# Gated mLSTM and sink-attention block with output projection and layer norm

A Trainium2 kernel in Tile, and a series of changes to it. Each change is traced through the code, then its result is given.

The kernel takes 512 prompt rows and 32 sample rows (T = 544) through input projections, an mLSTM branch, an attention branch with sinks, a gated merge, an output projection and a layer norm. `split` and `hilo` cut fp32 operands into a high and a low F32R part, and TensorE sums hi·hi, hi·lo and lo·hi into PSUM. `paired` forms the output columns two tiles at a time in seven half-products, gathered by the other engines. Side work such as `gates` or `attn_values` consists of generators in `live`, and `tick()` moves each on to its next `yield`. Tile orders conflicting accesses, tiles of one tag share a fixed number of slots (3 for "raw", 2 for "wh", 3 for "ev", 4 for "sm"), and `behind` places side work after a named instruction on the same engine.

## The inputs

The reference program's inputs, by name, type and shape:

~~~text
x_prompt: float32 [1, 512, 2048]
x_sample: float32 [8, 4, 2048]
state_mlstm_C: float32 [8, 4, 512, 512]
state_mlstm_n: float32 [8, 4, 512]
state_mlstm_m: float32 [8, 4]
state_attn_k: float32 [8, 128, 4, 64]
state_attn_v: float32 [8, 128, 4, 64]
w_in: float32 [2048, 18952]
b_igate: float32 [4]
b_fgate: float32 [4]
mlstm_norm_w: float32 [2048]
attn_sinks: float32 [32]
w_proj_m: float32 [2048, 2048]
w_proj_a: float32 [2048, 2048]
w_out: float32 [2048, 2048]
ln_w: float32 [2048]
ln_b: float32 [2048]
~~~

## The kernel

This version passes the check below. Parts that the changes do not touch are left out, as marked.

~~~python
from contextlib import ExitStack, contextmanager, nullcontext
import numpy as np
import concourse.bass as bass
from concourse import mybir
F32 = mybir.dt.float32
F32R = mybir.dt.float32r
AF = mybir.ActivationFunctionType
ALU = mybir.AluOpType
D = 2048
SEQ = 512
NB = 8
NTS = 4
NS = NB * NTS
T = SEQ + NS
HT = T // 2
KT = D // 128
MH = 4
MD = 512
AH = 32
KVH = 4
GRP = 8
HD = 64
QM, KM, VM, OM, ZM, QA, KA, VA_, ZA, GM, GA, GI = (
    0, 2048, 4096, 6144, 8192, 10240, 12288, 12544, 12800, 14848, 16896, 18944)
ALPHA = float(np.float32(2.0 ** 0.25))
EPS = 1e-5
NEG = -1.0e30
MSCALE = float(np.float32(MD ** -0.5))
SLOPES = [float(np.float32(2.0 ** (-8.0 * (h + 1) / AH))) for h in range(AH)]
# ... lines 30 to 56 left out
def build(tc, nc, i, o, dbg=None):
    es = ExitStack()
    with es:
        _build(tc, nc, i, o, es)
def _build(tc, nc, i, o, es):
    PSUM = bass.MemoryType.PSUM
    ALL = slice(0, 128)
    def pool(stack, name, bufs, space=None, side=None):
        kw = {"space": space} if space is not None else {}
        if space is None:
            kw["side"] = side or "right"
            kw["reuse_waits"] = "tile"
        return stack.enter_context(tc.tile_pool(name=name, bufs=bufs, **kw))
    y_p, y_s, C_p, n_p, m_p, kb_p, vb_p, C_s, n_s, m_s, kb_s, vb_s = o
    V, A, G, PE = nc.vector, nc.scalar, nc.gpsimd, nc.tensor
    cst = pool(es, "cst", 1, side="left")
    esL = es.enter_context(ExitStack())
    act = pool(esL, "act", 8, side="left")
    wr = pool(es, "wr", 3)
    wp = pool(es, "wp", 2)
    evp = pool(es, "ev", 3)
    psB = pool(es, "psB", 4, PSUM)
    esP, psA = es.enter_context(ExitStack()), {}
    class Banks:
        def __init__(self, *tiles):
            self.tiles = [t[:] for t in tiles]
        def __getitem__(self, at):
            return self.tiles[at[1]][at[0], at[2]]
        def out(self, dst):
            for f, t in enumerate(self.tiles):
                c = slice(f * HT, f * HT + HT)
                done = A.copy(dst[:, c], t[:, 0:HT])
            return done
    def open_psum(pairs, name="psP"):
        esP.close()
        psA["mm"] = pool(esP, name, pairs, PSUM)
        if pairs == 3:
            psA["sum"] = pool(esP, "psS", 1, PSUM)
# ... lines 95 to 97 left out
    def nm(s):
        count[0] += 1
        return f"{s}_{count[0]}"
    def sm():
        return psB.tile([128, 512], F32, tag="sm", name=nm("sm"))
    def ev(n=T):
        return evp.tile([128, n], F32, tag="ev", name=nm("ev"))
    def r32(ap):
        return ap.bitcast(F32)
    def two(ap):
        return ap.rearrange("p (a b) -> p a b", a=2)
    def blk(ap, n=4):
        return ap.rearrange("p (b x) -> p b x", b=n)
    live = []
    def spawn(g):
        live.append(g)
    state = {}
    def tick():
        for g in list(live):
            if next(g, StopIteration) is StopIteration:
                live.remove(g)
    def drain():
        while live:
            tick()
    cc = cst.tile([128, C_Q], F32, name="cc")
    nc.sync.dma_start(cc[:, C_ID:C_ID + 128], i["consts"][:, C_ID:C_ID + 128])
    ident = cc[:, C_ID:C_ID + 128]
    wn = cst.tile([128, 16], F32, name="wn")
    bi = cst.tile([4, 2], F32, name="bi")
    m0t = cst.tile([4, NB], F32, name="m0t")
    m0 = m0t[:]
    sinkb = cst.tile([128, AH], F32, name="sinkb")
    nsinkb = cst.tile([128, AH], F32, name="nsinkb")
    sinkc = cst.tile([128, 1], F32, name="sinkc")
    mh = cst.tile([128, 8], F32, name="mh")
    ones_r = cst.tile([128, 2], F32R, name="ones_r")
    colT1 = cst.tile([128, 5, 4, 4], F32, name="colT1")
    colT2 = cst.tile([128, 5, 3, 4], F32, name="colT2")
    nM = cst.tile([4, T], F32, name="nM")
    dcb = cst.tile([128, MH, NB], F32, name="dcb")
    dcc = cst.tile([8, MH], F32, name="dcc")
    m8r = cst.tile([128, 8], F32R, name="m8r")
    colW = cst.tile([128, 2, 4], F32, name="colW")
    d_brm = dr.tile([16, 128, T], F32, name="d_brm")
    d_bra = dr.tile([16, 128, T], F32, name="d_bra")
    d_qa = dr.tile([16, 128, NS], F32, name="d_qa")
    d_ka = dr.tile([2, 128, T], F32, name="d_ka")
    d_vr = dr.tile([T, 256], F32, name="d_vr")
    d_ks = dr.tile([NS, 256], F32, name="d_ks")
    d_q = dr.tile([16, 128, T], F32, name="d_q")
    d_k = dr.tile([16, 128, T], F32, name="d_k")
    d_v = dr.tile([16, 128, T], F32, name="d_v")
    d_g = dr.tile([16, 128, T], F32, name="d_g")
    d_sgm = dr.tile([16, 128, T], F32, name="d_sgm")
    d_sga = dr.tile([16, 128, T], F32, name="d_sga")
    d_t = dr.tile([16, 128, T], F32, name="d_t")
    d_y = dr.tile([16, 128, T], F32, name="d_y")
    d_n3 = dr.tile([8, 128, HT], F32, name="d_n3")
    d_s4 = dr.tile([8, 128, HT], F32, name="d_s4")
    def kview(name):
        return i[name].rearrange("(kt p) c -> p kt c", p=128)
    win = kview("w_in")
    def load_half(wv, c0, half):
        raw = wr.tile([128, 8, 128], F32, tag="raw", name=nm("raw"))
        state["load"] = nc.sync.dma_start(raw[:], wv[:, half * 8:half * 8 + 8, c0:c0 + 128])
        return raw
    def split(raw, p=None, tags=("wh", "wl")):
        p = p or wp
        wh = p.tile([128, 8, 128], F32R, tag=tags[0], name=nm("wh"))
        wl = p.tile([128, 8, 128], F32R, tag=tags[1], name=nm("wl"))
        state["wh"] = A.copy(wh[:], raw[:])
        state["wl"] = V.tensor_tensor(out=wl[:], in0=raw[:], in1=r32(wh[:]), op=ALU.subtract)
        return wh, wl
    @contextmanager
    def behind(*what):
        with ExitStack() as st:
            for w in what:
                st.enter_context(tc.issue_after(state[w].ins))
            yield
    def held(g):
        while True:
            with behind("wh", "wl"):
                if next(g, StopIteration) is StopIteration:
                    return
            yield
    def products(ps, half, wh, wl, xh, xl, cols, every=8):
        for kk in range(8):
            k = half * 8 + kk
            for n, (a, b) in enumerate(((wh, xh), (wh, xl), (wl, xh))):
                for f, c, w in cols:
                    PE.matmul(ps[ALL, f, 0:w], a[:, kk], b(k, c, w),
                              start=(k == 0 and n == 0), stop=(k == 15 and n == 2))
            if (k + 1) % every == 0:
                tick()
    EVEN = ((0, 0, 272), (1, 272, 272))
    def bank():
        return psA["mm"].tile([128, 512], F32, tag="bank", name=nm("bank"))
    def spare():
        return psA["sum"].tile([128, 512], F32, tag="sum", name=nm("sum"))
    def mm(last=None):
        return Banks(bank(), (last or bank)())
    def gemm(wv, c0, xh, xl, cols=EVEN, raws=(None, None), every=8, prio=0, before=None, last=None):
        ps = mm(last)
        for half in range(2):
# ... lines 202 to 211 left out
    def pv(ps, r=ALL):
        return ps[r, :, :272]
    def psamp(ps, r=ALL):
        return ps[r, 1, 240:272]
    def hilo(src, hi, lo, eng=None):
        A.copy(hi, src)
        (eng or V).tensor_tensor(out=lo, in0=src, in1=r32(hi), op=ALU.subtract)
    def act_tiles(p, s):
        return [p.tile([128, 4, T], F32R, tag="act", name=nm(s)) for _ in range(4)]
    def whole(tiles):
        return lambda k, c, w: tiles[k // 4][:, k % 4, c:c + w]
    def quad(p, s):
        return [p.tile([128, 8, HT], F32R, tag="act", name=nm(s + n)) for n in "hl"]
    a11, a21 = quad(act, "a11"), quad(act, "a21")
    xk2 = [[act.tile([128, 4, T], F32R, tag="act", name=nm("xk2")) for _ in range(2)] for _ in range(2)]
    def xview(p):
        def of(k, c, w):
            if k < 8:
                return (a11, a21)[c // HT][p][:, k, c % HT:c % HT + w]
            return xk2[p][k // 4 - 2][:, k % 4, c:c + w]
        return of
# ... lines 233 to 242 left out
    def t5(dt=F32, n=T):
        return t544.tile([128, n], dt, tag="t544", name=nm("t"))
# ... lines 245 to 285 left out
    def gates_half(ps, half):
        raw = wr.tile([128, 8, 128], F32, tag="raw", name=nm("graw"))
        nc.sync.dma_start(raw[:, :, 0:8], win[:, half * 8:half * 8 + 8, GI:GI + 8])
        wa = wp.tile([128, 8, 128], F32R, tag="wh", name=nm("wga"))
        wb = wp.tile([128, 8, 128], F32R, tag="wl", name=nm("wgb"))
# ... lines 291 to 298 left out
        for kk in range(8):
            k = half * 8 + kk
            for n, (a, b) in enumerate(((wa, xh), (wb, xl))):
                for f, c, w in EVEN:
                    PE.matmul(ps[f][:, :w], a[:, kk], b(k, c, w),
                              start=(k == 0 and n == 0), stop=(k == 15 and n == 1))
    def gates(ps):
        def row(n=T):
            return t5(n=n)[:4]
        def b48(ap):
            return ap.rearrange("p (b t) -> p b t", t=NTS)
        def bc4(ap):
            return ap.unsqueeze(2).to_broadcast([4, NB, NTS])
        ig, fg, u, u2 = row(), row(), row(), row()
        for f in range(2):
            c = slice(f * HT, f * HT + HT)
            A.copy(u[:, c], ps[f][64:68, :HT])
            A.copy(u2[:, c], ps[f][96:100, :HT])
            V.scalar_tensor_tensor(ig[:, c], ps[f][0:4, :HT], bi[:, 0:1], u[:, c], op0=ALU.add, op1=ALU.add)
            V.scalar_tensor_tensor(fg[:, c], ps[f][32:36, :HT], 0.0, u2[:, c], op0=ALU.add, op1=ALU.add)
        V.tensor_scalar(fg, fg, bi[:, 1:2], None, op0=ALU.add)
        for _ in range(8):
            yield
        e_ = row()
        A.activation(e_, fg, AF.Abs)
        A.activation(e_, e_, AF.Exp, scale=-1.0)
        yield
        dd, s, s2, p, lf = row(), u, u2, row(), row()
        V.tensor_scalar(dd, e_, 2.0, None, op0=ALU.add)
        V.reciprocal(dd, dd)
        V.tensor_tensor(out=s, in0=e_, in1=dd, op=ALU.mult)
        V.tensor_tensor(out=s2, in0=s, in1=s, op=ALU.mult)
        yield
# ... lines 332 to 334 left out
        V.scalar_tensor_tensor(p, p, 1.0, s, op0=ALU.add, op1=ALU.mult)
        V.tensor_scalar(lf, fg, 0.0, None, op0=ALU.min)
        V.scalar_tensor_tensor(lf, p, -2.0, lf, op0=ALU.mult, op1=ALU.add)
        yield
# ... lines 339 to 343 left out
        ap, d0 = lf, row()
        V.tensor_tensor(out=ap, in0=ig, in1=c, op=ALU.subtract)
        G.memset(d0, 0.0)
        V.tensor_copy(d0[:, 128:SEQ:128], c[:, 127:SEQ - 1:128])
# ... lines 348 to 363 left out
        def bc128(r, n):
            return r.unsqueeze(2).to_broadcast([4, n, 128])
# ... lines 366 to 373 left out
        V.tensor_tensor(out=b48(wl_[:, SEQ:T]), in0=b48(ap[:, SEQ:T]), in1=bc4(nMs), op=ALU.add)
        it, dc = am[:, 0:NS], am[:, NS:NS + NB]
        V.tensor_tensor(out=b48(it), in0=b48(nM[:, SEQ:T]), in1=bc4(m0), op=ALU.add)
        V.tensor_tensor(out=dc, in0=m0, in1=nMs, op=ALU.add)
# ... lines 378 to 385 left out
        V.tensor_copy(T1[96:100, 0:128], A3)
        reps = []
        for src in (T2, T1, T2):
            rep = t5(n=128)
            if reps:
                V.tensor_copy(rep[:].rearrange("p (b r t) -> p b r t", b=NB, r=4),
                              src[:, SEQ:T].rearrange("p (b t) -> p b t", t=NTS).unsqueeze(2).to_broadcast([128, NB, 4, NTS]))
            else:
                V.tensor_copy(rep[:].rearrange("p (r t) -> p r t", r=4),
                              src[:, SEQ:T].unsqueeze(1).to_broadcast([128, 4, NS]))
            reps.append(rep)
        for _ in range(10):
            yield
        for src, rep, dst, m in ((T2, reps[0], colT2, 3), (T1, reps[1], colT1, 4)):
            pt, pt2 = sm(), sm()
            for b in range(4):
                PE.transpose(pt[:, b * 128:b * 128 + 128], src[:, b * 128:b * 128 + 128], ident)
            PE.transpose(pt2[:, 0:128], rep[:], ident)
            if src is T2:
                PE.transpose(pt2[:, 128:256], reps[2][:], ident)
                V.tensor_copy(colW[:, 0], pt2[:, 192:196])
                V.tensor_scalar(colW[:, 1], pt2[:, 192:196], cc[:, C_R + 10:C_R + 11], None, op0=ALU.mult)
            V.tensor_copy(dst[:, 0:4], pt[:].rearrange("p (b d x) -> p b d x", b=4, d=4)[:, :, 0:m, 0:4])
            V.tensor_copy(dst[:, 4], pt2[:, 0:128].rearrange("p (d x) -> p d x", d=4)[:, 0:m, 0:4])
        pd = sm()
        for h in range(MH):
            PE.matmul(pd[:, h * 8:h * 8 + 8], cc[0:4, C_ID + h:C_ID + h + 1].to_broadcast([4, 128]), dc,
                      start=True, stop=True)
        V.tensor_copy(dcb[:].rearrange("p h b -> p (h b)"), pd[:, 0:32])
        pd2 = sm()
        PE.transpose(pd2[:8, 0:4], dc, ident[:4, :4])
        V.tensor_copy(dcc[:], pd2[:8, 0:4])
    def attn_values(kk, vt):
        yield
        yield
        pt, pt2 = sm(), sm()
        for b in range(4):
            PE.transpose(pt[:, b * 128:b * 128 + 128], vt[:, b * 128:b * 128 + 128], ident)
        PE.transpose(pt2[:32, 0:128], vt[:, SEQ:T], ident)
        cs = slice(kk * 128, kk * 128 + 128)
        vr, vs = ev(512), ev(128)
        A.copy(vr[:], pt[:])
        V.tensor_copy(vs[:32], pt2[:32, 0:128])
        nc.sync.dma_start(d_vr[0:SEQ, cs].rearrange("(b p) c -> p b c", p=128), blk(vr[:]))
        nc.sync.dma_start(d_vr[SEQ:T, cs], vs[:32])
        nc.sync.dma_start(vb_p[0].rearrange("t k d -> t (k d)")[:, cs], vr[:, 384:512])
    def attn_keys(kk, kt):
        nc.sync.dma_start(d_ka[kk], kt[:])
        yield
# ... lines 435 to 444 left out
    def x_sums():
        for ch in range(4):
            ks_ = slice(ch * 2, ch * 2 + 2)
            r11, r21, r22 = (tx.tile([128, 2, HT], F32, tag="tx", name=nm("tx")) for _ in range(3))
# ... lines 449 to 462 left out
    def last_sum(s4):
        for ch in range(4):
            ks_ = slice(ch * 2, ch * 2 + 2)
            r12, r2 = (tx.tile([128, 2, HT], F32, tag="tx", name=nm("tx"))[:] for _ in range(2))
            k0 = (ch * 2) % 4
            h12, l12 = (r32(xk2[p][ch // 2][:, k0:k0 + 2, 0:HT]) for p in range(2))
            V.tensor_tensor(out=r12, in0=h12, in1=l12, op=ALU.add)
            V.tensor_tensor(out=r2, in0=r32(n2[0][:, ks_]), in1=r32(n2[1][:, ks_]), op=ALU.add)
            V.tensor_tensor(out=r12, in0=r12, in1=r2, op=ALU.subtract)
            hilo(r12, s4[0][:, ks_], s4[1][:, ks_])
            yield
    def ahead_of_sums():
        return tc.high_priority(offset=150)
    def gates_between(half):
        with ahead_of_sums():
            gates_half(gates_ps, half)
# ... lines 479 to 502 left out
    def quarter(t):
        return lambda p, k: t[p][:, k]
    def side_by_side(c):
        return lambda p, k: xk2[p][k // 4][:, k % 4, c:c + HT]
    XS = [quarter(a11), quarter(s1), quarter(n2), side_by_side(0), quarter(n3), quarter(s4), side_by_side(HT)]
    BANK = [0, 1, 2, 0, 2, 1, 2]
    def raw2():
        return wr2.tile([128, 8, 128], F32, tag="raw2", name=nm("raw2"))
    def load_a(w):
        w["b11"], w["b12"] = (load_half(w["wv"], c0, 0) for c0 in (w["cA"], w["cB"]))
    def load_b(w):
        for n, c0 in (("b22", w["cB"]), ("b21", w["cA"])):
            w[n] = raw2()
            state["load"] = nc.sync.dma_start(w[n][:], w["wv"][:, 8:16, c0:c0 + 128])
    def prepare(w, n):
        def add(out, a, b):
            if w.get("acc") and out == a and n != 2:
                G.dma_start(out=w[out][:], in_=w[b][:], accum_op=ALU.add)
            else:
                V.tensor_tensor(out=w[out][:], in0=w[a][:], in1=w[b][:], op=ALU.add)
# ... lines 523 to 543 left out
    def gather(w, n):
        A0, D0, B0 = (w["bank", b][:, :HT] if ("bank", b) in w else None for b in range(3))
        sc = w["scale"]
        if n == 0:
            w["p1"] = pe_.tile([128, HT], F32, tag="p1", name=nm("p1"))
# ... lines 549 to 568 left out
    AHEAD = 400
    def paired(work, first=iter(()), early=False):
        steps = [(w, n) for w in work for n in range(7)]
        ready = 0
        load_a(work[0])
        load_b(work[0])
        for at, (w, n) in enumerate(steps):
            while ready < min(at + 3, len(steps)):
                with tc.high_priority(offset=AHEAD), (behind("wh", "wl") if at == 0 else nullcontext()):
                    prepare(*steps[ready])
                ready += 1
            if early and at == 0:
                next(first)
            p = at // 7 + 1
            if n == 4 and "fetch" in w:
                w["fetch"]()
            if p < len(work):
                if n == 3:
                    load_a(work[p])
                elif n == 4:
                    load_b(work[p])
            half_product(w, n)
            with tc.high_priority(offset=AHEAD):
                gather(w, n)
            next(first, None)
            if n == 6:
                w["end"](w["O1"], w["O2"])
            tick()
    esB = ExitStack()
    bp = {}
    def open_attention():
        for name, bufs in (("b1", 1), ("bs", 2), ("bt", 1), ("bq", 2), ("bm", 2)):
            bp[name] = pool(esB, name, bufs)
    def btile(p, shape, tag, dt=F32):
        return bp[p].tile(shape, dt, tag=tag, name=nm(tag))
    def scores_tile():
        return btile("bs", [128, 4, 256], "s")
    def kv_head(kvh):
# ... lines 607 to 614 left out
        VA = btile("b1", [128, 4, 128], "VA", F32R)
# ... lines 616 to 683 left out
    def until(cond):
        while not cond():
            tick()
# ... lines 687 to 726 left out
    def sample_attention():
        t1, t2 = pool(esT, "t1", 1), pool(esT, "t2", 1)
        gas = t1.tile([128, 16, NS], F32, name="gas")
        qraw = t1.tile([128, 2, GRP, NS], F32, name="qraw")
        qas = t1.tile([128, 2, NB, GRP, NTS], F32, name="qas")
        kas = t1.tile([128, 2, NS], F32, name="kas")
        vas = t1.tile([32, 256], F32, name="vas")
# ... lines 734 to 741 left out
        kb = t1.tile([128, NB, 256], F32, name="kb")
        vb = t1.tile([128, NB, 256], F32, name="vb")
        nc.sync.dma_start(kb[:], i["state_attn_k"].rearrange("b t k d -> t b (k d)"))
        nc.sync.dma_start(vb[:], i["state_attn_v"].rearrange("b t k d -> t b (k d)"))
        E = t1.tile([128, NB, 132], F32, name="E")
        En = t1.tile([128, NB, NS], F32, name="En")
        G.memset(En[:], 0.0)
        st = t1.tile([128, 4, NB], F32, name="sast")
# ... lines 750 to 753 left out
        def keysT(b2_):
            kTs = []
            for bb in range(2):
                pk = sm()
                for kk in range(2):
                    PE.transpose(pk[:, kk * 128:kk * 128 + 128], kb[:, b2_ * 2 + bb, kk * 128:kk * 128 + 128], ident)
                kT = t1.tile([128, 2, 128], F32, tag=f"kT{bb}", name=nm("kT"))
                A.copy(kT[:].rearrange("p a b -> p (a b)"), pk[:, 0:256])
                kTs.append(kT)
            return kTs
# ... lines 764 to 784 left out
        V.tensor_scalar(st[:, 0], st[:, 0], sinkc[:], -1.0, op0=ALU.max, op1=ALU.mult)
        for b in range(NB):
            A.activation(E[:, b], E[:, b], AF.Exp, bias=st[:, 0, b:b + 1], accum_out=st[:, 1, b:b + 1])
            if b % 2:
# ... lines 789 to 791 left out
        V.tensor_tensor(out=st[:, 1], in0=st[:, 1], in1=st[:, 2], op=ALU.add)
        V.reciprocal(st[:, 1], st[:, 1])
        for b in range(NB):
            V.tensor_scalar(En[:, b, b * 4:b * 4 + 4], E[:, b, 128:132], st[:, 1, b:b + 1], None, op0=ALU.mult)
            A.activation(E[:, b, 0:128], E[:, b, 0:128], AF.Copy, scale=st[:, 1, b:b + 1])
            if b % 2:
                yield
        for _ in range(3):
            yield
        po = sm()
        for b in range(NB):
            if b % 2 == 0:
                PTs = []
                for bb in range(2):
                    pt = sm()
                    PE.transpose(pt[:, 0:128], E[:, b + bb, 0:128], ident)
                    PE.transpose(pt[:32, 128:256], En[:, b + bb], ident)
                    p_, t_ = (t1, "kT") if b % 4 else (t2, "PT")
                    PT = p_.tile([128, 2, 128], F32, tag=f"{t_}{bb}", name=nm("PT"))[:].rearrange("p a b -> p (a b)")
                    A.copy(PT[:, 0:128], pt[:, 0:128])
                    V.tensor_copy(PT[:32, 128:256], pt[:32, 128:256])
                    PTs.append(PT)
                yield
                yield
            PT = PTs[b % 2]
            for kvh in range(KVH):
                dst = po[(kvh % 2) * 64:(kvh % 2) * 64 + 64, (kvh // 2) * 256 + b * 32:(kvh // 2) * 256 + b * 32 + 32]
                tp = (0, (kvh % 2) * 64)
                PE.matmul(dst, vb[:, b, kvh * 64:kvh * 64 + 64], PT[:, kvh * 32:kvh * 32 + 32], start=True, stop=False, tile_position=tp)
                PE.matmul(dst, vas[:, kvh * 64:kvh * 64 + 64], PT[:32, 128 + kvh * 32:160 + kvh * 32], start=False, stop=True, tile_position=tp)
        for kvh in range(KVH):
            src = po[(kvh % 2) * 64:(kvh % 2) * 64 + 64, (kvh // 2) * 256:(kvh // 2) * 256 + 256].rearrange(
                "p (b g t) -> p g b t", b=NB, g=GRP)
            for a in range(2):
                gv = gas[a * 64:a * 64 + 64, kvh * 4:kvh * 4 + 4].rearrange("p k (b t) -> p k b t", t=NTS)
                V.tensor_tensor(out=gv, in0=src[:, a::2], in1=gv, op=ALU.mult)
        nc.sync.dma_start(d_bra[:, :, SEQ:T].rearrange("k p t -> p k t"), gas[:])
    def layernorm_rows(n, den, em, parts, hn, w):
        s = w.tile([128, 16], F32, tag="lns", name=nm("lns"))[:n]
        st = w.tile([128, 2, 6], F32, tag="lnst", name=nm("lnst"))[:n]
        V.scalar_tensor_tensor(s[:, 0:1], den, -1.0, em, op0=ALU.mult, op1=ALU.max)
        V.tensor_tensor(out=s[:, 0:1], in0=den, in1=s[:, 0:1], op=ALU.max)
        V.reciprocal(s[:, 0:1], s[:, 0:1])
        for n_, part in enumerate(parts):
            V.bn_stats(st[:, n_], part)
        V.bn_aggr(s[:, 2:4], st[:, 0:len(parts)])
        V.scalar_tensor_tensor(s[:, 4:5], s[:, 3:4], s[:, 0:1], s[:, 0:1], op0=ALU.mult, op1=ALU.mult)
        V.tensor_scalar(s[:, 4:5], s[:, 4:5], EPS, None, op0=ALU.add)
# ... lines 840 to 849 left out
    def open_samples():
        for name, bufs in (("s1p", 1), ("sC", 2), ("sw", 2)):
            sp[name] = pool(esS, name, bufs)
    def st1(shape, tag, dt=F32, p="s1p"):
        return sp[p].tile(shape, dt, tag=tag, name=nm(tag))
    def w512():
        return sp["sw"].tile([128, 512], F32, tag="w", name=nm("w"))
    def load_C(h, s, c):
        ct = sp["sC"].tile([128, 4, 512], F32, tag="C", name=nm("C"))
        nc.sync.dma_start(ct[:], i["state_mlstm_C"][s::2, h, c * 128:c * 128 + 128, :].rearrange("b p v -> p b v"))
        return ct
    def by_part(ap):
        return ap.rearrange("p c (b r t) -> p (c b) r t", b=NB, r=4)
    def four_parts(src):
        rep = st1([128, 4, 128], "rep")
        G.tensor_copy(by_part(rep[:]), src[:].rearrange("p c (b t) -> p (c b) t", t=NTS).unsqueeze(2)
                      .to_broadcast([128, 4 * NB, 4, NTS]))
        return rep
    def rows_of_parts(out, hi, ps, at, scales):
        low = st1([128, 512], "rep")
        A.activation(hi[:], ps[:], AF.Copy, scale=scales[0])
        A.activation(low[:], ps[:], AF.Copy, scale=scales[1])
        V.scalar_tensor_tensor(out[:], r32(hi[:]), cc[:, at:at + 1], low[:], op0=ALU.mult, op1=ALU.add)
# ... lines 873 to 951 left out
    def sample_head(h):
# ... lines 953 to 956 left out
        def store():
            with tc.issue_after(state["load"].ins):
                for dst, src in stores:
                    nc.sync.dma_start(dst, src)
            stores.clear()
        for s in range(2):
            Ab = st1([128, 512], "Ab", F32R)
            G.tensor_scalar(Ab[:], r32(r["kA"][:]), cc[:, C_R + 8 + s:C_R + 9 + s], None, op0=ALU.mult)
            for c in range(4):
# ... lines 966 to 978 left out
                if (s, c) == (0, 0):
                    pC = r["sum"] = psA["sum"].tile([128, 512], F32, tag="sum", name=nm("sum"))
# ... lines 981 to 1001 left out
    def samples():
# ... lines 1003 to 1012 left out
        for k in range(PF):
            st = pf.tile([128, T], F32, tag="pf", name=nm("pf"))
            nc.sync.dma_start(st[:], d_bra[k])
            ahead.append(st)
    def to(dst, ct):
        return lambda o: nc.sync.dma_start(dst[ct], o[:])
    def end_store(dA, ctA, dB, ctB):
        def end(o1, o2):
            nc.sync.dma_start(dA[ctA], o1[:])
            nc.sync.dma_start(dB[ctB], o2[:])
        return end
    def end_oz(k):
        def end(o, z_):
            sg = st1([128, T], "sz", p="pz")
            A.activation(sg[:], z_[:], AF.Sigmoid)
            A.activation(o[:], o[:], AF.Sigmoid)
            V.scalar_tensor_tensor(sg[:], z_[:], wn[:, k:k + 1], sg[:], op0=ALU.mult, op1=ALU.mult)
            G.tensor_tensor(out=sg[:], in0=sg[:], in1=o[:], op=ALU.mult)
            nc.sync.dma_start(d_g[k], sg[:])
        return end
    def end_gates(dA, ctA, dB, ctB):
        def end(o1, o2):
            for d_, ct, o_ in ((dA, ctA, o1), (dB, ctB, o2)):
                A.activation(o_[:], o_[:], AF.Sigmoid)
                nc.sync.dma_start(d_[ct], o_[:])
        return end
    def pair(cA, cB, end, scale=1.0):
        return dict(wv=win, cA=cA, cB=cB, scale=scale, end=end)
    def after(end, done):
        def both(o1, o2):
            end(o1, o2)
            done()
        return both
    def vkq(h):
        for c0, d_, sc in ((VM, d_v, 1.0), (KM, d_k, 1.0), (QM, d_q, MSCALE)):
            for c in (0, 2):
                k = h * 4 + c
                e = end_store(d_, k, d_, k + 1)
                if c == 2 and d_ is d_q:
                    e = after(e, lambda: chain_.extend((h,) if h < MH - 1 else (h, None)))
                yield pair(c0 + k * 128, c0 + k * 128 + 128, e, sc)
    def oz(h):
        for c in range(4):
            k = h * 4 + c
            e = end_oz(k)
            yield pair(OM + k * 128, ZM + k * 128, after(e, lambda: gated.append(h)) if c == 3 else e)
    merge_gates = [pair(GA + ct * 128, GM + ct * 128, end_gates(d_sga, ct, d_sgm, ct)) for ct in range(16)]
    fill = merge_gates[:7] + [w for h in range(2) for w in vkq(h)]
    work = [fill.pop(0) for _ in range(3)]
    n_fill = len(fill)
    for k in range(16):
        work.append(pair(QA + k * 128, ZA + k * 128, end_qz(k)))
        while len(fill) > n_fill * (15 - k) // 16:
            work.append(fill.pop(0))
    for w in work:
        w["acc"] = True
    for part, h in ((oz, 0), (oz, 1), (vkq, 2), (vkq, 3), (oz, 2), (oz, 3)):
        work += part(h)
    work += merge_gates[7:]
    last = last_sum(s4)
    spawn(gates_)
    def then_attentions():
        while any(g.__name__ in ("attn_values", "attn_keys") for g in live):
            yield
        for src, dst in ((d_ks, kb_s), (d_vr[SEQ:T], vb_s)):
            nc.sync.dma_start(dst[:, 124:128].rearrange("b t k d -> b t (k d)"), src.rearrange("(b t) c -> b t c", t=NTS))
        yield from attentions()
    spawn(then_attentions())
    spawn(samples())
    def behind_keys(g):
        while True:
            with behind("out"):
                if next(g, StopIteration) is StopIteration:
                    return
            yield
# ... lines 1088 to 1093 left out
        def steps():
            for k in range(KT):
                if k < len(ahead):
                    st = ahead[k]
                else:
                    st = tmp(k)
                    nc.sync.dma_start(st[:], src[k])
                hilo(st[:], hs[k // 4][:, k % 4], los[k // 4][:, k % 4])
                yield
# ... lines 1103 to 1116 left out
    def t5(dt=F32):
        return t544.tile([128, 512], dt, tag="t544", name=nm("t"))
    def f5(dt=F32):
        return wA2.tile([128, 512], dt, tag="f5", name=nm("f"))
    vh = wA1.tile([128, 4, 2, 258], F32R, name="vh")
    vl = wA1.tile([128, 4, 2, 258], F32R, name="vl")
    ph = wA1.tile([128, 1280], F32R, name="ph")
    pl = wA1.tile([128, 1280], F32R, name="pl")
    dm = wA1.tile([128, 1280], F32, name="dm")
    npc = wA1.tile([128, 16], F32, name="npc")
    G.memset(r32(vh[:, :, :, 256:258]), 1.0)
    G.memset(r32(vl[:, :, :, 256:258]), 0.0)
    POFF = [0, 512, 896, 1152]
    def values(h, c, vt):
        pt = sm()
        for b in range(4):
            PE.transpose(pt[:, b * 128:b * 128 + 128], vt[:, b * 128:b * 128 + 128], ident)
        dst = (ALL, slice(None), c // 2, slice((c % 2) * 128, (c % 2) * 128 + 128))
        hilo(blk(pt[:]), vh[dst], vl[dst])
        yield
    def keys(h, c, kt):
# ... lines 1138 to 1143 left out
        kwh = wA2.tile([128, 512], F32R, tag="kwh", name=nm("kwh"))
        kwl = wA2.tile([128, 512], F32R, tag="kwl", name=nm("kwl"))
# ... lines 1146 to 1207 left out
    def load4(d_, h):
        out = []
        for c in range(4):
            t_ = t5()
            nc.sync.dma_start(t_[:], d_[h * 4 + c][:, 0:SEQ])
            out.append(t_)
        return out
# ... lines 1215 to 1248 left out
    def finish_n():
        pt = sm()
        PE.transpose(pt[:16, 0:128], npc[:], ident)
        nrow = f5()
        V.tensor_copy(nrow[:16, 0:128], pt[:16, 0:128])
        nc.sync.dma_start(n_p[0].rearrange("h (c p) -> (h c) p", p=128), nrow[:16, 0:128])
    def c5t():
        return c5.tile([128, T], F32, tag="c5", name=nm("c5"))
# ... lines 1257 to 1259 left out
    def fr():
        return late["fr"].tile([128, 2, HT], F32, tag="fr", name=nm("fr"))
    def fetched(srcs):
        out = []
        with behind("load"):
            for src in srcs:
                st = fr()
                nc.sync.dma_start(st[:], src.rearrange("k p t -> p k t"))
                out.append(st[:])
        return out
    def quarters(k):
        return fetched([d_brm[k0 + k:k0 + k + 2, :, c:c + HT] for k0, c in ((0, 0), (0, HT), (8, HT), (8, 0))])
    def chunks_of(src):
        return fetched([src[k:k + 2] for k in range(0, 8, 2)])
    def first_forms(f11, f1, f2, f12):
        nxt = quarters(0)
        for _ in range(3):
            yield
        for k in range(0, 8, 2):
            for _ in range(2):
                yield
            ks = slice(k, k + 2)
            r11, r21, r22, r12 = nxt
            with behind("wh", "wl"):
                V.tensor_tensor(out=r22, in0=r22, in1=r21, op=ALU.subtract)
                G.tensor_tensor(out=r21, in0=r21, in1=r11, op=ALU.add)
                nc.sync.dma_start(d_n3[ks].rearrange("k p t -> p k t"), r21)
                hilo(r11, f11[0][:, ks], f11[1][:, ks])
            yield
            with behind("wh", "wl"):
                V.tensor_tensor(out=r11, in0=r11, in1=r22, op=ALU.subtract)
                hilo(r22, f1[0][:, ks], f1[1][:, ks])
            yield
            with behind("wh", "wl"):
                hilo(r12, f12[0][:, ks], f12[1][:, ks])
                G.tensor_tensor(out=r12, in0=r12, in1=r11, op=ALU.subtract)
                nc.sync.dma_start(d_s4[ks].rearrange("k p t -> p k t"), r12)
            yield
            with behind("wh", "wl"):
                hilo(r11, f2[0][:, ks], f2[1][:, ks])
            if k < 6:
                nxt = quarters(k + 2)
            for _ in range(2):
                yield
    def split_form(f, raws, sign=1.0, pool_=False):
        with behind("wh", "wl"):
            for n, raw in enumerate(raws):
                hi, lo = f[0][:, n * 2:n * 2 + 2], f[1][:, n * 2:n * 2 + 2]
                A.activation(hi, raw, AF.Copy, scale=sign)
                if pool_:
                    G.tensor_tensor(out=lo, in0=raw, in1=r32(hi), op=ALU.subtract)
                else:
                    V.scalar_tensor_tensor(lo, raw, sign, r32(hi), op0=ALU.mult, op1=ALU.subtract)
    def beside_merge(f3, f4, f22):
        split_form(f3, chunks_of(d_n3), -1.0)
        raws = chunks_of(d_s4)
        yield
        yield
        split_form(f4, raws)
        raws = chunks_of(d_brm[8:16, :, HT:T])
        yield
        yield
        split_form(f22, raws, pool_=True)
        for _ in range(46):
            yield
        for q in range(4):
            yh_.append(act3.tile([128, 4, T], F32R, tag="act", name=nm("yh")))
            yl_.append(act3.tile([128, 4, T], F32R, tag="act", name=nm("yl")))
            for ct in range(q * 4, min(q * 4 + 4, 14)):
                st = c5t()
                nc.gpsimd.dma_start(st[:], d_y[ct])
                hilo(st[:], yh_[q][:, ct % 4], yl_[q][:, ct % 4])
            yield
    def merged(p):
        w = dict(wv=wm, cA=p * 256, cB=p * 256 + 128, scale=1.0, acc=True)
        def fetch():
            w["in"] = []
            for d_ in (d_sgm, d_t):
                for ct in (2 * p, 2 * p + 1):
                    st = fr()[:].rearrange("p a b -> p (a b)")
                    nc.sync.dma_start(st, d_[ct])
                    w["in"].append(st)
        def end(o1, o2):
            g1, g2, t1_, t2_ = w["in"]
            for ct, o, g, t_ in ((2 * p, o1, g1, t1_), (2 * p + 1, o2, g2, t2_)):
                V.tensor_tensor(out=g, in0=o[:], in1=g, op=ALU.mult)
                V.tensor_tensor(out=g, in0=g, in1=t_, op=ALU.add)
                if p < 7:
                    nc.sync.dma_start(d_y[ct], g)
                else:
                    late[ct] = g
        w.update(fetch=fetch, end=end)
        return w
    for ct in range(16):
        sg = c5t()
        nc.sync.dma_start(sg[:], d_sga[ct])
        ps = gemm(wa_, ct * 128, bah, bal, every=2, prio=150 if "fr" in late else 0)
        with tc.high_priority(offset=AHEAD):
            for f in range(2):
                c = slice(f * HT, f * HT + HT)
                V.tensor_tensor(out=sg[:, c], in0=ps[ALL, f, 0:HT], in1=sg[:, c], op=ALU.mult)
        nc.sync.dma_start(d_t[ct], sg[:])
        if "fr" not in late and (not live or ct == 15):
            drain()
            esA.close()
            act3 = pool(esE, "act3", 8)
            late["fr"] = pool(esR, "fr", 4)
            wr2 = pool(esR, "wr2b", 3)
            pe_ = pool(esR, "peb", 1)
            f11, f1, f2, f12 = (quad(act3, n_) for n_ in ("f11", "f1", "f2", "f12"))
            spawn(first_forms(f11, f1, f2, f12))
    drain()
    f3, f4, f22 = (quad(act, n_) for n_ in ("f3", "f4", "f22"))
    XS = [quarter(f) for f in (f11, f1, f2, f12, f3, f4, f22)]
    with tc.manual_schedule(engines={PE.engine}):
        yh_, yl_ = [], []
        paired([merged(p) for p in range(8)], beside_merge(f3, f4, f22), early=True)
    wo_raw = [load_half(wo, 0, 0), load_half(wo, 128, 0), load_half(wo, 0, 1)]
    yh, yl = whole(yh_), whole(yl_)
    for ct in (14, 15):
        hilo(late[ct], yh_[3][:, ct % 4], yl_[3][:, ct % 4])
    esR.close()
    esL.close()
    esD = ExitStack()
    d1 = pool(esD, "d1", 1)
    z = d1.tile([128, 4, D], F32, name="z")
    lw = d1.tile([128, D], F32, name="lw")
    lb = d1.tile([128, D], F32, name="lb")
    zs, lwq, lbq = (d1.tile([128, 512], F32, name=nm("zs"))[:] for _ in range(3))
    stt = d1.tile([128, 5, 4, 6], F32, name="stt")
    mv = d1.tile([128, 5, 4], F32, name="mv")
    wD = pool(esD, "wD", 1)
    ys_rows = y_s.rearrange("b t d -> (b t) d")
    xrows = i["x_prompt"][0].rearrange("(t p) d -> p t d", p=128)
    def load_rows(q):
        r, cs = slice(q * 32, q * 32 + 32), slice(q * 512, q * 512 + 512)
        nc.sync.dma_start(z[:, :, cs], xrows[:, :, cs])
        nc.sync.dma_start(zs[r], xs_src[:, cs])
    cq = d1.tile([128, 128], F32, name="cq")
    def load_ln():
        nc.sync.dma_start(cq[:], i["consts"][:, C_Q:C_Q + 128])
        nc.sync.dma_start(lw[:], i["ln_w"].partition_broadcast(128))
        nc.sync.dma_start(lb[:], i["ln_b"].partition_broadcast(128))
        for q in range(4):
            r, cs = slice(q * 32, q * 32 + 32), slice(q * 512, q * 512 + 512)
            nc.sync.dma_start(lwq[r], i["ln_w"][cs].partition_broadcast(32))
            nc.sync.dma_start(lbq[r], i["ln_b"][cs].partition_broadcast(32))
    CUT = ((0, 0, 256), (1, 256, 288))
    def add_residual(ct, ot, lo, hi):
        cs = slice(ct * 128, ct * 128 + 128)
        pt = sm()
# ... lines 1411 to 1415 left out
        if hi == 5:
# ... lines 1417 to 1420 left out
            V.scalar_tensor_tensor(zs[r, c0:c0 + 128], zs[r, c0:c0 + 128], ALPHA, pt2[:32, 0:128],
                                   op0=ALU.mult, op1=ALU.add)
    def stats(lo, hi, c4):
        for t in range(lo, min(hi, 4)):
            V.bn_stats(stt[:, t, c4], z[:, t, c4 * 512:c4 * 512 + 512])
    def evac(ot, ps, parts=(0, 1)):
        for f, c, w in CUT:
            if f in parts:
                A.copy(ot[:, c:c + w], ps[ALL, f, 0:w])
    def residual_task(ct, ot):
        add_residual(ct, ot, 0, 5)
        if ct % 4 == 3:
            yield
            stats(0, 4, ct // 4)
# ... lines 1435 to 1449 left out
    CHUNKS = ((1280, 2048, True), (0, 1280, False))
    LAST = ((1280, 1664, True), (1664, 2048, True), (0, 896, False), (896, 1280, False))
# ... lines 1452 to 1470 left out
    def tail_task(ct, ot):
        add_residual(ct, ot, 2, 5)
        yield
    def add_rows(t):
        cs = slice(D - G3 * 128, D)
        V.scalar_tensor_tensor(z[:, t, cs], z[:, t, cs], ALPHA, rows[t][:, 0:G3 * 128], op0=ALU.mult, op1=ALU.add)
        stats(t, t + 1, 3)
        moments(t)
    rows = {}
    def rows_of(t, meanwhile):
        ps = rows[t] = sm()
        for k in range(KT):
            if k == 2:
                meanwhile()
            yk = slice(t * 128, t * 128 + 128)
            hi, lo = yh_[k // 4][:, k % 4, yk], yl_[k // 4][:, k % 4, yk]
            for n, (a, p) in enumerate(((hi, 0), (hi, 1), (lo, 0))):
                for c, w, b in ((0, 256, w2[k // 8][p][:, k % 8].rearrange("p g c -> p (g c)")),
                                (256, 128, w1[k // 8][p][:, k % 8])):
                    PE.matmul(ps[:, c:c + w], a, b, start=(k == 0 and n == 0 and c == 0),
                              stop=(k == KT - 1 and n == 2 and c > 0), skip_group_check=True)
    def first_two():
        both = [mm(), mm()]
        for half in range(2):
            ws = []
            for ct in range(2):
                ws.append(split(wo_raw[half * 2 + ct]))
                if half == 0 and ct == 1:
                    wo_raw.append(load_half(wo, 128, 1))
                    load_rows(0)
            for k0 in (0, 4):
                for ps, (wh, wl) in zip(both, ws):
                    for kk in range(k0, k0 + 4):
                        k = half * 8 + kk
                        for n, (a, b) in enumerate(((wh, yh), (wh, yl), (wl, yh))):
                            for f, c, w in CUT:
                                PE.matmul(ps[ALL, f, 0:w], a[:, kk], b(k, c, w),
                                          start=(k == 0 and n == 0), stop=(k == 15 and n == 2))
        return both
    G3 = 3
    both = first_two()
    for ct in range(16 - G3):
        if ct < 2:
            ps = both[ct]
        else:
            raws = [load_half(wo, ct * 128, half) for half in range(2)]
            if ct % 3 == 0 and ct < 12:
                load_rows(ct // 3)
# ... lines 1519 to 1524 left out
    w2 = [[wD.tile([128, 8, 2, 128], F32R, name=nm("w2")) for p in range(2)] for half in range(2)]
# ... lines 1526 to 1550 left out
_INS = ["x_prompt", "x_sample", "state_mlstm_C", "state_mlstm_n", "state_mlstm_m", "state_attn_k", "state_attn_v",
        "w_in", "b_igate", "b_fgate", "mlstm_norm_w", "attn_sinks", "w_proj_m", "w_proj_a", "w_out", "ln_w", "ln_b"]
_OUTS = [(1, SEQ, D), (NB, NTS, D), (1, MH, MD, MD), (1, MH, MD), (1, MH), (1, 128, KVH, HD), (1, 128, KVH, HD),
         (NB, MH, MD, MD), (NB, MH, MD), (NB, MH), (NB, 128, KVH, HD), (NB, 128, KVH, HD)]
def kernel(**inputs):
# ... lines 1556 to 1560 left out
    for name in _INS:
        a = np.ascontiguousarray(inputs[name])
        arrays[f"in_{name}"] = a
        args[name] = nc.dram_tensor(f"in_{name}", a.shape, mybir.dt.from_np(a.dtype), kind="ExternalInput").ap()
    c = constants()
    arrays["in_consts"] = c
    args["consts"] = nc.dram_tensor("in_consts", c.shape, F32, kind="ExternalInput").ap()
    outs = [nc.dram_tensor(f"out_{n}", s, F32, kind="ExternalOutput").ap() for n, s in enumerate(_OUTS)]
# ... lines 1569 to 1573 left out
~~~

## The check

Each version is built for the chip and then run in the instruction-level simulator with its race detector on. The run must end, and the outputs must be finite and agree with the reference within bounds. A version can fail by a data race (a PSUM bank conflict among them), a semaphore race, a deadlock, NaN or inf, wrong values, a read of memory that it has not written, or a refusal by the build. The simulator fills memory that was never written with NaN and refuses most reads of bytes that still belong to an earlier tile. Tile gives a tile its slot at its first write; tiles of one tag take their slots in the order in which the code first writes them, while other ready work may be reordered; a deadlock over slots is found when the kernel is built.

## Change 1, to the kernel above

This one passes the check and is taken as given; a later change starts from it.

~~~diff
--- before.py
+++ after.py
@@ -82,10 +82,10 @@
             self.tiles = [t[:] for t in tiles]
         def __getitem__(self, at):
             return self.tiles[at[1]][at[0], at[2]]
-        def out(self, dst):
+        def out(self, dst, func=AF.Copy):
             for f, t in enumerate(self.tiles):
                 c = slice(f * HT, f * HT + HT)
-                done = A.copy(dst[:, c], t[:, 0:HT])
+                done = A.activation(dst[:, c], t[:, 0:HT], func)
             return done
     def open_psum(pairs, name="psP"):
         esP.close()
@@ -159,7 +159,7 @@
     win = kview("w_in")
     def load_half(wv, c0, half):
         raw = wr.tile([128, 8, 128], F32, tag="raw", name=nm("raw"))
-        state["load"] = nc.sync.dma_start(raw[:], wv[:, half * 8:half * 8 + 8, c0:c0 + 128])
+        state["load"] = state["raw"] = nc.sync.dma_start(raw[:], wv[:, half * 8:half * 8 + 8, c0:c0 + 128])
         return raw
     def split(raw, p=None, tags=("wh", "wl")):
         p = p or wp
~~~

## Change 2, to the kernel above

~~~diff
--- before.py
+++ after.py
@@ -317,7 +317,7 @@
             V.scalar_tensor_tensor(ig[:, c], ps[f][0:4, :HT], bi[:, 0:1], u[:, c], op0=ALU.add, op1=ALU.add)
             V.scalar_tensor_tensor(fg[:, c], ps[f][32:36, :HT], 0.0, u2[:, c], op0=ALU.add, op1=ALU.add)
         V.tensor_scalar(fg, fg, bi[:, 1:2], None, op0=ALU.add)
-        for _ in range(8):
+        for _ in range(2):
             yield
         e_ = row()
         A.activation(e_, fg, AF.Abs)
@@ -325,7 +325,9 @@
         yield
         dd, s, s2, p, lf = row(), u, u2, row(), row()
         V.tensor_scalar(dd, e_, 2.0, None, op0=ALU.add)
-        V.reciprocal(dd, dd)
+        for f in range(2):
+            V.reciprocal(dd[:, f * HT:f * HT + HT], dd[:, f * HT:f * HT + HT])
+            yield
         V.tensor_tensor(out=s, in0=e_, in1=dd, op=ALU.mult)
         V.tensor_tensor(out=s2, in0=s, in1=s, op=ALU.mult)
         yield
~~~

The change shortens a wait in gates from eight yields to two and computes the reciprocal of dd in two halves, with a yield after each. Two things are to be checked: whether the t544 and sm tiles of gates still obtain slots without a circular wait at their earlier ticks, and whether both halves of dd are inverted exactly once before s is formed.

When the shortened wait begins, gates holds four written t544 rows: ig, fg, u and u2. Both new yields come after the first writes of `e_` and `dd`, so six rows hold slots there. `p` and `lf` have only been named by their `row()` calls. The existing yield after `s2` also stands on those six, because `s, s2` are `u, u2`. Neither new suspension holds more than that one, and the order of the rows is unchanged.

Six yields go and two come, so the rest runs four ticks sooner. The first `sm()` still follows `for _ in range(10):`, and from there to the end gates never yields. PE fills and V empties pt, pt2, pd and pd2 within one resumption, so none of these "sm" tiles is carried across a tick.

HT is 272 and `dd` is 544 wide. The slices 0:272 and 272:544 are disjoint, cover the row, and each is its own input and output. `V.tensor_scalar(dd, e_, 2.0, None, op0=ALU.add)` comes before both, and the product forming `s` after both. Tile orders these accesses, so each element is inverted once.

Verdict: it passes the check.

Result: the version passed the check.

## Change 3, on top of change 1

~~~diff
--- before.py
+++ after.py
@@ -317,7 +317,7 @@
             V.scalar_tensor_tensor(ig[:, c], ps[f][0:4, :HT], bi[:, 0:1], u[:, c], op0=ALU.add, op1=ALU.add)
             V.scalar_tensor_tensor(fg[:, c], ps[f][32:36, :HT], 0.0, u2[:, c], op0=ALU.add, op1=ALU.add)
         V.tensor_scalar(fg, fg, bi[:, 1:2], None, op0=ALU.add)
-        for _ in range(8):
+        for _ in range(2):
             yield
         e_ = row()
         A.activation(e_, fg, AF.Abs)
@@ -325,7 +325,9 @@
         yield
         dd, s, s2, p, lf = row(), u, u2, row(), row()
         V.tensor_scalar(dd, e_, 2.0, None, op0=ALU.add)
-        V.reciprocal(dd, dd)
+        for f in range(2):
+            V.reciprocal(dd[:, f * HT:f * HT + HT], dd[:, f * HT:f * HT + HT])
+            yield
         V.tensor_tensor(out=s, in0=e_, in1=dd, op=ALU.mult)
         V.tensor_tensor(out=s2, in0=s, in1=s, op=ALU.mult)
         yield
@@ -1295,42 +1297,53 @@
                 G.tensor_tensor(out=r12, in0=r12, in1=r11, op=ALU.subtract)
                 nc.sync.dma_start(d_s4[ks].rearrange("k p t -> p k t"), r12)
             yield
+            if k < 6:
+                nxt = quarters(k + 2)
             with behind("wh", "wl"):
                 hilo(r11, f2[0][:, ks], f2[1][:, ks])
-            if k < 6:
-                nxt = quarters(k + 2)
             for _ in range(2):
                 yield
-    def split_form(f, raws, sign=1.0, pool_=False):
+    def split_form(f, raws, sign=1.0, at=0):
         with behind("wh", "wl"):
-            for n, raw in enumerate(raws):
+            for n, raw in enumerate(raws, at):
                 hi, lo = f[0][:, n * 2:n * 2 + 2], f[1][:, n * 2:n * 2 + 2]
                 A.activation(hi, raw, AF.Copy, scale=sign)
-                if pool_:
-                    G.tensor_tensor(out=lo, in0=raw, in1=r32(hi), op=ALU.subtract)
-                else:
-                    V.scalar_tensor_tensor(lo, raw, sign, r32(hi), op0=ALU.mult, op1=ALU.subtract)
-    def beside_merge(f3, f4, f22):
-        split_form(f3, chunks_of(d_n3), -1.0)
-        raws = chunks_of(d_s4)
-        yield
-        yield
-        split_form(f4, raws)
-        raws = chunks_of(d_brm[8:16, :, HT:T])
-        yield
-        yield
-        split_form(f22, raws, pool_=True)
-        for _ in range(46):
-            yield
-        for q in range(4):
+                V.scalar_tensor_tensor(lo, raw, sign, r32(hi), op0=ALU.mult, op1=ALU.subtract)
+    def split_y(*cts):
+        if cts[0] % 4 == 0:
             yh_.append(act3.tile([128, 4, T], F32R, tag="act", name=nm("yh")))
             yl_.append(act3.tile([128, 4, T], F32R, tag="act", name=nm("yl")))
-            for ct in range(q * 4, min(q * 4 + 4, 14)):
-                st = c5t()
-                nc.gpsimd.dma_start(st[:], d_y[ct])
-                hilo(st[:], yh_[q][:, ct % 4], yl_[q][:, ct % 4])
-            yield
-    def merged(p):
+        with behind("wh", "wl"):
+            for ct in cts:
+                hilo(late[ct], yh_[-1][:, ct % 4], yl_[-1][:, ct % 4])
+    def beside_merge(f3, f4, f22, room):
+        split_form(f3, chunks_of(d_n3), -1.0)
+        stage = []
+        with behind("load", "raw"):
+            for tile_, src in zip(room, (d_s4, d_brm[8:16, :, HT:T])):
+                st = tile_[:].rearrange("p a (b t) -> p (a b) t", b=2)
+                nc.sync.dma_start(st, src.rearrange("k p t -> p k t"))
+                stage.append(st)
+        for f, st in zip((f4, f22), stage):
+            for n in range(4):
+                if n % 2 == 0:
+                    yield
+                split_form(f, [st[:, n * 2:n * 2 + 2]], at=n)
+        for _ in range(45):
+            yield
+        def ask(ct, eng):
+            late[ct] = c5t()[:]
+            eng.dma_start(late[ct], d_y[ct])
+        for ct in range(2):
+            ask(ct, nc.sync)
+        yield
+        for ct in range(0, 10, 2):
+            split_y(ct, ct + 1)
+            if ct < 4:
+                for c in (ct, ct + 1):
+                    ask(c + 2, nc.gpsimd)
+            yield
+    def merged(p, room):
         w = dict(wv=wm, cA=p * 256, cB=p * 256 + 128, scale=1.0, acc=True)
         def fetch():
             w["in"] = []
@@ -1343,11 +1356,10 @@
             g1, g2, t1_, t2_ = w["in"]
             for ct, o, g, t_ in ((2 * p, o1, g1, t1_), (2 * p + 1, o2, g2, t2_)):
                 V.tensor_tensor(out=g, in0=o[:], in1=g, op=ALU.mult)
-                V.tensor_tensor(out=g, in0=g, in1=t_, op=ALU.add)
-                if p < 7:
+                late[ct] = room[ct // 4 % 2][:, ct % 4] if 6 <= ct < 14 else g
+                V.tensor_tensor(out=late[ct], in0=g, in1=t_, op=ALU.add)
+                if p < 3:
                     nc.sync.dma_start(d_y[ct], g)
-                else:
-                    late[ct] = g
         w.update(fetch=fetch, end=end)
         return w
     for ct in range(16):
@@ -1369,15 +1381,19 @@
             f11, f1, f2, f12 = (quad(act3, n_) for n_ in ("f11", "f1", "f2", "f12"))
             spawn(first_forms(f11, f1, f2, f12))
     drain()
-    f3, f4, f22 = (quad(act, n_) for n_ in ("f3", "f4", "f22"))
+    f3, f4 = quad(act, "f3"), quad(act, "f4")
+    room = [act.tile([128, 4, T], F32, tag="act", name=nm("room")) for _ in range(2)]
+    f22 = quad(act, "f22")
     XS = [quarter(f) for f in (f11, f1, f2, f12, f3, f4, f22)]
     with tc.manual_schedule(engines={PE.engine}):
         yh_, yl_ = [], []
-        paired([merged(p) for p in range(8)], beside_merge(f3, f4, f22), early=True)
+        paired([merged(p, room) for p in range(8)], beside_merge(f3, f4, f22, room), early=True)
     wo_raw = [load_half(wo, 0, 0), load_half(wo, 128, 0), load_half(wo, 0, 1)]
+    with tc.high_priority(offset=AHEAD):
+        wo_split = [split(raw) for raw in wo_raw[:2]]
+    split_y(10, 11)
+    split_y(12, 13, 14, 15)
     yh, yl = whole(yh_), whole(yl_)
-    for ct in (14, 15):
-        hilo(late[ct], yh_[3][:, ct % 4], yl_[3][:, ct % 4])
     esR.close()
     esL.close()
     esD = ExitStack()
@@ -1492,12 +1508,12 @@
     def first_two():
         both = [mm(), mm()]
         for half in range(2):
-            ws = []
-            for ct in range(2):
-                ws.append(split(wo_raw[half * 2 + ct]))
-                if half == 0 and ct == 1:
-                    wo_raw.append(load_half(wo, 128, 1))
-                    load_rows(0)
+            if half == 0:
+                ws = wo_split
+                wo_raw.append(load_half(wo, 128, 1))
+                load_rows(0)
+            else:
+                ws = [split(raw) for raw in wo_raw[2:]]
             for k0 in (0, 4):
                 for ps, (wh, wl) in zip(both, ws):
                     for kk in range(k0, k0 + 4):
~~~

The change retimes gates, moves a quarters call earlier, stages merge inputs in room tiles, keeps later merged rows on chip, and splits two wo halves early. Two things are to be checked: whether quarters(k + 2) can obtain its "fr" slots while r11 awaits its last hilo, and whether every late[ct] still holds its merged rows when split_y reads it.

`late["fr"] = pool(esR, "fr", 4)` has four slots, all held by r11, r21, r22 and r12. At the moved call r21's DMA to `d_n3`, r22's hilo into f1 and r12's DMA to `d_s4` are already issued. Only r11 has an access left, `hilo(r11, f2[0][:, ks], f2[1][:, ks])`. Three DMAs take the free slots and the fourth waits for that hilo. The hilo needs r11, f2 and splits recorded earlier, and no tick intervenes; nothing it needs comes from the new DMAs, so no circle closes.

f3, f4, room and f22 fill act's eight slots. The staged rows in room are split by step 3 of `paired`, and the first `end` into room comes at step 27. In room, ct 6 and 7 take room[1] rows 2 and 3, ct 8 to 11 all of room[0], and ct 12 and 13 room[1] rows 0 and 1: eight distinct places.

Rows 0 to 5 go to `d_y` and return through `ask`; each pair is split before the next is asked for. Rows 14 and 15 stay in the last "fr" tiles, and `split_y(12, 13, 14, 15)` precedes `esR.close()` and `esL.close()`.

Verdict: it passes the check.

Result: the version passed the check.

## Change 4, to the kernel above

This one passes the check and is taken as given; later changes start from it.

~~~diff
--- before.py
+++ after.py
@@ -394,9 +394,10 @@
                 V.tensor_copy(rep[:].rearrange("p (r t) -> p r t", r=4),
                               src[:, SEQ:T].unsqueeze(1).to_broadcast([128, 4, NS]))
             reps.append(rep)
-        for _ in range(10):
+        for _ in range(14):
             yield
         for src, rep, dst, m in ((T2, reps[0], colT2, 3), (T1, reps[1], colT1, 4)):
+            yield
             pt, pt2 = sm(), sm()
             for b in range(4):
                 PE.transpose(pt[:, b * 128:b * 128 + 128], src[:, b * 128:b * 128 + 128], ident)
@@ -407,6 +408,7 @@
                 V.tensor_scalar(colW[:, 1], pt2[:, 192:196], cc[:, C_R + 10:C_R + 11], None, op0=ALU.mult)
             V.tensor_copy(dst[:, 0:4], pt[:].rearrange("p (b d x) -> p b d x", b=4, d=4)[:, :, 0:m, 0:4])
             V.tensor_copy(dst[:, 4], pt2[:, 0:128].rearrange("p (d x) -> p d x", d=4)[:, 0:m, 0:4])
+        yield
         pd = sm()
         for h in range(MH):
             PE.matmul(pd[:, h * 8:h * 8 + 8], cc[0:4, C_ID + h:C_ID + h + 1].to_broadcast([4, 128]), dc,
~~~

## Change 5, on top of change 4

~~~diff
--- before.py
+++ after.py
@@ -394,10 +394,9 @@
                 V.tensor_copy(rep[:].rearrange("p (r t) -> p r t", r=4),
                               src[:, SEQ:T].unsqueeze(1).to_broadcast([128, 4, NS]))
             reps.append(rep)
-        for _ in range(14):
+        for _ in range(10):
             yield
         for src, rep, dst, m in ((T2, reps[0], colT2, 3), (T1, reps[1], colT1, 4)):
-            yield
             pt, pt2 = sm(), sm()
             for b in range(4):
                 PE.transpose(pt[:, b * 128:b * 128 + 128], src[:, b * 128:b * 128 + 128], ident)
@@ -408,7 +407,6 @@
                 V.tensor_scalar(colW[:, 1], pt2[:, 192:196], cc[:, C_R + 10:C_R + 11], None, op0=ALU.mult)
             V.tensor_copy(dst[:, 0:4], pt[:].rearrange("p (b d x) -> p b d x", b=4, d=4)[:, :, 0:m, 0:4])
             V.tensor_copy(dst[:, 4], pt2[:, 0:128].rearrange("p (d x) -> p d x", d=4)[:, 0:m, 0:4])
-        yield
         pd = sm()
         for h in range(MH):
             PE.matmul(pd[:, h * 8:h * 8 + 8], cc[0:4, C_ID + h:C_ID + h + 1].to_broadcast([4, 128]), dc,
@@ -800,30 +798,29 @@
                 yield
         for _ in range(3):
             yield
-        po = sm()
-        for b in range(NB):
-            if b % 2 == 0:
-                PTs = []
-                for bb in range(2):
-                    pt = sm()
-                    PE.transpose(pt[:, 0:128], E[:, b + bb, 0:128], ident)
-                    PE.transpose(pt[:32, 128:256], En[:, b + bb], ident)
-                    p_, t_ = (t1, "kT") if b % 4 else (t2, "PT")
-                    PT = p_.tile([128, 2, 128], F32, tag=f"{t_}{bb}", name=nm("PT"))[:].rearrange("p a b -> p (a b)")
-                    A.copy(PT[:, 0:128], pt[:, 0:128])
-                    V.tensor_copy(PT[:32, 128:256], pt[:32, 128:256])
-                    PTs.append(PT)
+        turned = t1.tile([128, NB, 256], F32, tag="kb", name="turned")
+        PT, PN = turned[:, 0:4].rearrange("p a b -> p (a b)"), turned[:32, 4:8].rearrange("p a b -> p (a b)")
+        for src, dst, n in ((En, PN, 32), (E, PT, 128)):
+            for q in range(2):
+                pt = sm()
+                for b in range(4):
+                    PE.transpose(pt[:n, b * 128:b * 128 + 128], src[:, q * 4 + b, 0:n], ident)
+                (A.copy if q else V.tensor_copy)(dst[:, q * 512:q * 512 + 512], pt[:n])
                 yield
-                yield
-            PT = PTs[b % 2]
-            for kvh in range(KVH):
-                dst = po[(kvh % 2) * 64:(kvh % 2) * 64 + 64, (kvh // 2) * 256 + b * 32:(kvh // 2) * 256 + b * 32 + 32]
-                tp = (0, (kvh % 2) * 64)
-                PE.matmul(dst, vb[:, b, kvh * 64:kvh * 64 + 64], PT[:, kvh * 32:kvh * 32 + 32], start=True, stop=False, tile_position=tp)
-                PE.matmul(dst, vas[:, kvh * 64:kvh * 64 + 64], PT[:32, 128 + kvh * 32:160 + kvh * 32], start=False, stop=True, tile_position=tp)
+        yield
+        po = [sm(), sm()]
+        for kk in range(2):
+            PE.matmul(po[kk][:], vas[:, kk * 128:kk * 128 + 128], PN.rearrange("p (b x) -> p b x", b=NB)[:, :, kk * 64:kk * 64 + 64],
+                      start=True, stop=False, skip_group_check=True)
+        yield
+        for kk in range(2):
+            for b in range(NB):
+                PE.matmul(po[kk][:, b * 64:b * 64 + 64], vb[:, b, kk * 128:kk * 128 + 128],
+                          PT[:, b * 128 + kk * 64:b * 128 + kk * 64 + 64], start=False, stop=(b == NB - 1), skip_group_check=True)
+            yield
         for kvh in range(KVH):
-            src = po[(kvh % 2) * 64:(kvh % 2) * 64 + 64, (kvh // 2) * 256:(kvh // 2) * 256 + 256].rearrange(
-                "p (b g t) -> p g b t", b=NB, g=GRP)
+            src = po[kvh // 2][(kvh % 2) * 64:(kvh % 2) * 64 + 64].rearrange(
+                "p (b s g t) -> p s g b t", b=NB, s=2, g=GRP)[:, kvh % 2]
             for a in range(2):
                 gv = gas[a * 64:a * 64 + 64, kvh * 4:kvh * 4 + 4].rearrange("p k (b t) -> p k b t", t=NTS)
                 V.tensor_tensor(out=gv, in0=src[:, a::2], in1=gv, op=ALU.mult)
@@ -1058,8 +1055,8 @@
             k = h * 4 + c
             e = end_oz(k)
             yield pair(OM + k * 128, ZM + k * 128, after(e, lambda: gated.append(h)) if c == 3 else e)
-    merge_gates = [pair(GA + ct * 128, GM + ct * 128, end_gates(d_sga, ct, d_sgm, ct)) for ct in range(16)]
-    fill = merge_gates[:7] + [w for h in range(2) for w in vkq(h)]
+    merge_gates = [pair(GA + ct * 128, GM + ct * 128, end_gates(d_sga, ct, d_sgm, ct)) for ct in range(1, 16)]
+    fill = merge_gates[:6] + [w for h in range(2) for w in vkq(h)]
     work = [fill.pop(0) for _ in range(3)]
     n_fill = len(fill)
     for k in range(16):
~~~

The change restores the shorter waits in gates, batches sample_attention's transposes into turned and its value products into two po banks, and starts merge_gates at ct 1 with six entries in fill. Two things are to be checked: whether each po[kk] block read through src sums the vas and vb products of its own kvh, and whether every d_sga[ct] and d_sgm[ct] read later is written.

The vas matmul with start=True covers all 512 columns of `po[kk]`, one bank. The eight vb matmuls then add 64 columns each with start=False, which the Trainium skill's PSUM page describes as accumulation where the written bits are set. Rows 0 to 63 carry kvh 2·kk and rows 64 to 127 carry 2·kk + 1. Each batch's 64 columns are two kvh groups of 32. `"p (b s g t) -> p s g b t", b=NB, s=2, g=GRP)[:, kvh % 2]` keeps the group that matches the rows, so each block read is the sum for its own kvh.

`merge_gates` now has 15 entries, ct 1 to 15. `merge_gates[:6]` puts ct 1 to 6 into fill, and `work += merge_gates[7:]` starts at index 7, which is ct 8. In the printed lines only `end_gates` in these pairs stores `d_sga` and `d_sgm`, so rows 0 and 7 of both get no pair.

The merge loop runs `for ct in range(16):`, and its first pass issues `nc.sync.dma_start(sg[:], d_sga[ct])` with ct = 0. All 128 × 544 elements fetched were never written and are NaN. The missing row 7 and the `d_sgm` rows are read only later.

Verdict: it produces NaN or inf.

Result: the version produced NaN or inf.

~~~text
NonfiniteError: d_sga_109 has 69632 nan elements, 100%
~~~
